# A change to a kernel

A Trainium2 kernel in raw Bass. Each change is traced through the code before it is run; then its result is given, and at the end why.

## The inputs

From the reference program:

~~~python
D_MODEL = 1024
BATCH = 1
SEQ = 256
DEPTH = 1
CHUNK = 64
Q_BLOCK = 128
TOKEN_BLOCK = 128
EPS = 1e-6
SB_HEADS = 8
SB_HEAD_DIM = 64
SB_WIDTH = SB_HEADS * SB_HEAD_DIM
MLA_HEADS = 8
MLA_NOPE_DIM = 64
MLA_ROPE_DIM = 32
MLA_QK_DIM = MLA_NOPE_DIM + MLA_ROPE_DIM
MLA_V_DIM = 64
MLA_Q_RANK = 384
MLA_KV_RANK = 256
MLA_WIDTH = MLA_HEADS * MLA_V_DIM
ROPE_THETA = 10000.0
MIX_WIDTH = SB_WIDTH + MLA_WIDTH
IN_SPLITS = (SB_WIDTH, 2 * SB_WIDTH, 3 * SB_WIDTH,
             3 * SB_WIDTH + MLA_Q_RANK,
             3 * SB_WIDTH + MLA_Q_RANK + MLA_KV_RANK)
IN_PROJ_WIDTH = 3 * SB_WIDTH + MLA_Q_RANK + MLA_KV_RANK + MLA_ROPE_DIM
PEER_HEADS = 8
PEER_N_KEYS = 128
PEER_N_EXPERTS = PEER_N_KEYS * PEER_N_KEYS
PEER_KEY_DIM = 256
PEER_HALF_DIM = PEER_KEY_DIM // 2
PEER_TOPK = 16
DEPTH_2 = 2
GRID_W = 64
CTX_LEN = 256
FOURIER_WIDTH = D_MODEL // 4
FOURIER_GROUPS = 4
FOURIER_GROUP_DIM = FOURIER_WIDTH // FOURIER_GROUPS
DIFF_WIDTH = D_MODEL - FOURIER_WIDTH
def setup_inputs(seed=0):
    out = dict(first_inputs(seed))
    for name, value in second_inputs(seed + 1).items():
        if name != "x":
            out[name + "_2"] = value
    return out
def setup_inputs(seed=0):
    import zlib
    import numpy as np
    out = dict(_drawn_inputs(seed))
    spreads = {}
    factors = {'cq_norm': 5.559,
     'ckv_norm': 3.715,
     'q_norm': 4.879,
     'k_norm': 4.94,
     'sb_out_norm': 4.996,
     'mla_out_norm': 5.003,
     'ffn_norm': 8.0,
     'peer_w_q': 4.932,
     'peer_sub_keys': 4.917,
     'peer_u': 5.431,
     'peer_v': 4.919,
     'mix_norm_g_2': 2.792,
     'ev_lambda_q2_2': 8.0,
     'ev_lambda_k2_2': 8.0,
     'ev_subln_g_2': 25.98,
     'od_pw1_b_2': 43.292,
     'od_dw_b_2': 34.499,
     'od_ln_g_2': 91.336,
     'od_ln_b_2': 200.0,
     'od_pw2_b_2': 156.907,
     'ada_b_2': 3.474,
     'ffn_norm_g_2': 8.0,
     'ev_lambda_q1_2': 6.025,
     'ev_lambda_k1_2': 3.77}
    for name, (base, spread) in spreads.items():
        noise = np.random.default_rng([zlib.crc32(name.encode()), seed]).standard_normal(out[name].shape)
        drawn = base * np.exp(spread * noise) if base else spread * noise
        out[name] = __import__('jax').numpy.asarray(drawn.astype(out[name].dtype))
    for name, factor in factors.items():
        out[name] = (out[name] * factor).astype(out[name].dtype)
    return out
~~~

## The kernel

This version passes the check below. Parts that the changes do not touch are left out, as marked.

~~~python
from contextlib import ExitStack
import numpy as np
import concourse.bass as bass
from concourse import mybir
ALU = mybir.AluOpType
ACT = mybir.ActivationFunctionType
F32 = mybir.dt.float32
F32R = mybir.dt.float32r
I32 = mybir.dt.int32
U32 = mybir.dt.uint32
AX = mybir.AxisListType
P = 128
T = 256
TB = T // P
D = 1024
KC = D // P
EPS = 1e-6
H1 = 8
SBD = 64
# ... lines 20 to 24 left out
H2, VD = 6, 128
S2 = 2 * T
# ... lines 27 to 30 left out
PE_CONV = (3, 4, 5, 6, 7)
# ... lines 32 to 37 left out
NB = 4
LAMBDA_INIT = 0.2
FF_PEEL, FF_UNROLL, FF_LOOPS = 3, 4, 4
GB = 4
ROUND = 12582912.0
SB_ADA = 32
def ada_after(i, part):
    n = 4 * i + 2 * part
    return [("ada", n), ("ada", n + 1)] if n < SB_ADA else []
IN_ORDER = (6, 7, 8, 0, 1, 2, 3, 4, 5)
def plan_tiles():
# ... lines 49 to 57 left out
    t += [("eo", c) for c in range(8)]
    for layer in range(2):
        if layer:
            t += [("pw1", c) for c in range(16)] + [("pw2", c) for c in range(8)]
        for f in range(NF):
            t += [("a", layer, f), ("b", layer, f)]
            if f:
                t.append(("d", layer, f - 1))
        t.append(("d", layer, NF - 1))
    return t
def attention_rounds():
    for i in range(H1 + 4):
# ... lines 70 to 82 stand in the diff
        order += [("rep", c)] + ([("pw1", c + 3)] if c + 3 < KC else [])
        if c > PE_CONV[0]:
            order.append(("conv", c - 1))
    return order + [("rep", PE_CONV[-1]), ("conv", PE_CONV[-2]), ("mean", 0), ("conv", PE_CONV[-1])]
def plan_groups():
    uq, ukv = ([(what, tb, hf) for hf in range(2) for tb in range(TB)] for what in ("uq", "ukv"))
    g = [("lam",), ("norm", 0), ("in", 6), ("in", 7), ("in", 8), ("norm", 1), ("in", 0), ("norm", 2)]
    g += uq + [("in", 1)] + ukv + [("in", 2), ("in", 3), ("in", 4), ("in", 5)]
    for i, new, one, two_, three, four in attention_rounds():
        if three is not None:
            g.append(("pT", three))
        if new is not None:
            g.append(("z", new))
        if one is not None:
            g.append(("t", one))
        if new is not None:
            g.append(("qkT", new))
        if one is not None:
            g.append(("s", one))
        if i == H1 + 3:
            g.append(("norm", 3))
    g += [("norm", 4)] + [("wo", c) for c in range(4)]
    g += [("norm", 5)] + [("pq", c) for c in range(8)]
    g += [("ss", tb, q) for tb in range(TB) for q in range(4)]
    g += [("u", c) for c in range(UT // 2)]
    g += [("rt", 0), ("rt", 1)]
    g += [("u", c) for c in range(UT // 2, UT)]
    g += [("g", c) for c in range(T // GB)]
    g += [("vt", q) for q in range(4)]
    g += [("norm", 6)] + [("q", c) for c in range(3)] + [("f", 0), ("norm", 7)]
    g += [("fy", 0), ("fy", 1), ("fz", 0), ("fw", 0)]
# ... lines 114 to 125 stand in the diff
    g += [(what, c) for what, c in conv_order() if what != "rep"]
    g += [("norm", 10)] + [("pw2", c) for c in range(4)]
    g.append(("norm", 11))
    g += [(x, 1, f) for f in range(NF) for x in ("fa", "fb")]
    g.append(("norm", 12))
    return g
TILES = plan_tiles()
GROUPS = plan_groups()
TILE_NO = {name: n for n, name in enumerate(TILES)}
GROUP_NO = {name: n for n, name in enumerate(GROUPS)}
# ... lines 136 to 163 left out
PARAMS = [("attn_norm", 8), ("cq_norm", 3), ("ckv_norm", 2), ("sb_out_norm", 4), ("mla_out_norm", 4),
          ("ffn_norm", 8), ("ada_b", 96), ("mix_norm_g", 16), ("ffn_norm_g", 16), ("subln", 1),
          ("pw1_b", 16), ("dw_w", PE_CONV[0] * CONV), ("dw_p", len(PE_CONV) * TAPG * 4), ("dw_b", 8), ("ln_g", 8), ("ln_b", 8), ("pw2_b", 8),
          ("final_g", 8), ("cc", 16), ("lambdas", 4), ("q_norm", 96), ("k_norm", 96), ("fw", 128)]
CONSTS = [("ident", 128), ("ones", 128), ("iota", 128), ("ntri", 128), ("nones", 128),
# ... lines 169 to 176 left out
def build(nc, d):
    with ExitStack() as ctx:
        def sb(name, shape, dt=F32):
            return ctx.enter_context(nc.sbuf_tensor(name, shape, dt))
        def sem(name):
            return ctx.enter_context(nc.semaphore(name))
# ... lines 183 to 205 left out
        small = sb("small", [P, 64])
# ... lines 207 to 210 left out
        acc = [ctx.enter_context(nc.psum_tensor(f"acc{i}", [P, 512], F32)) for i in range(4)]
# ... lines 212 to 215 left out
        ident, ones, iota = con("ident"), con("ones"), con("iota")
# ... lines 217 to 234 left out
        kpe = a1["kpe"].rearrange("p (b n) -> p b n", b=TB)
# ... lines 236 to 241 left out
        qt = a1["qt"].rearrange("p (b h e) -> p b h e", b=TB, h=H1)
        kt = a1["kt"].rearrange("p (b h e) -> p b h e", b=TB, h=H1)
        vt = a1["vt"].rearrange("p (b h e) -> p b h e", b=TB, h=H1)
# ... lines 245 to 251 left out
        sc = a2["sc"].rearrange("p (b m n) -> p b m n", b=TB, n=NKEY)
        cand = a2["cand"].rearrange("p (h n) -> p h n", h=PH)
        oh = a2["oh"].rearrange("p (n a) -> p n a", a=TOPK)
        a2r = cut([("s", 256), ("iu", 256), ("i", 256), ("b", 128), ("bu", 128), ("ab", 256), ("au", 256),
                   ("out", TB * 384)], base=J * T // 2 + 12288)
# ... lines 257 to 261 left out
        r_out = a2r["out"].rearrange("p (b q n) -> p b q n", b=TB, q=3)
# ... lines 263 to 266 left out
        a3_spec = ([("cst2", c2n), ("ctx", 2048), ("hc", 2048), ("kall", H2 * S2), ("vall", 4 * H2 * VD),
                  ("qf", H2 * T), ("rot", H2 * T), ("fT", 2 * T), ("Y", TB * 512), ("ZT", 2 * T),
                  ("E0", 2 * S2), ("E1", 2 * S2), ("aT", 4 * T), ("oT", H2 * T), ("osq", H2 * T),
                  ("orn", H2 * T), ("mix2", 2048), ("fs", 2 * T), ("fg", 2 * T)])
        a3, a3_at = cut(a3_spec), offsets(a3_spec)[0]
        hch, hcl = (nc.alloc_sbuf_tensor_at(name, [P, KC, T], F32R, offset=arena_at + 4 * a3_at[place][0])
                    for name, place in (("hch", "ctx"), ("hcl", "osq")))
        c2 = {k: a3["cst2"][:, a:b] for k, (a, b) in c2o.items()}
        ctxT = a3["ctx"].rearrange("p (c t) -> p c t", t=T)
        hc = a3["hc"].rearrange("p (c t) -> p c t", t=T)
        kall = a3["kall"].rearrange("p (h s) -> p h s", h=H2)
        vall = a3["vall"].rearrange("p (s n) -> p s n", s=4)
        qf = a3["qf"].rearrange("p (h t) -> p h t", h=H2)
        rot = a3["rot"].rearrange("p (h t) -> p h t", h=H2)
# ... lines 281 to 288 stand in the diff
        fg = a3["fg"].rearrange("p (b t) -> p b t", b=2)
        a4 = cut([("up", KC * UPW), ("cv", 2048), ("cv2", 2048), ("xc", 2048), ("sig", 512),
                  ("diag", len(PE_CONV) * TAPG * P), ("rep", 2 * 4 * REPW)], base=c2n + 4096)
        upad = a4["up"].rearrange("p (c n) -> p c n", c=KC)
        cv = a4["cv"].rearrange("p (c t) -> p c t", t=T)
        cv2 = a4["cv2"].rearrange("p (c t) -> p c t", t=T)
        xc = a4["xc"].rearrange("p (c t) -> p c t", t=T)
# ... lines 296 to 337 left out
        ada_used = sem("ada_used")
        rows_copied = sem("rows_copied")
        columns_made = sem("columns_made")
        ada_ready = sem("ada_ready")
        x_added = sem("x_added")
        v_by_act, v_by_dve = sem("v_by_act"), sem("v_by_dve")
        rotated = sem("rotated")
# ... lines 345 to 353 stand in the diff
        final = sem("final")
        o_done, o_moved = sem("o_done"), sem("o_moved")
        mo_done, mo_moved = sem("mo_done"), sem("mo_moved")
        latent_weights = sem("latent_weights")
        gates = sem("gates")
        padded = sem("padded")
        diagonals = sem("diagonals")
# ... lines 361 to 366 left out
        def split_high(n, it=None, per=0):
# ... lines 368 to 372 left out
            nc.scalar.activation(wh[:, q % 2, :], ring[:, s, :], ACT.Copy).then_inc(high_ready, 1)
# ... lines 374 to 388 left out
        def full(eng, name):
            b = GROUP_NO[name] % NB
            if name in LAST_TILE:
                used(eng, LAST_TILE[name])
            else:
                eng.wait_ge(bank_full[b], bank_fills(name))
            return psr[b]
        def drains(ins, name):
            return ins.then_inc(bank_drained[GROUP_NO[name] % NB], 1)
        def drained(eng, name):
            b, u = use(GROUP_NO[name], NB)
            eng.wait_ge(bank_drained[b], u + 1)
# ... lines 401 to 408 left out
            def do(self, ins):
                ins.then_inc(self.s, 1)
                self.n += 1
                self.eng.wait_ge(self.s, self.n)
# ... lines 413 to 479 left out
        def _(pe):
            mm = nc.tensor.matmul
            g_at = [0]
            def bank(name):
                assert GROUPS[g_at[0]] == name, (GROUPS[g_at[0]], name)
                b, u = use(g_at[0], NB)
                g_at[0] += 1
                if u:
                    pe.wait_ge(bank_drained[b], u)
                return psr[b]
            def fills(ins, name):
                ins.then_inc(bank_full[GROUP_NO[name] % NB], 1)
# ... lines 492 to 576 left out
            def columns(pair):
                pe.wait_ge(rows_copied, pair + 1)
                for m in range(2):
                    n = 4 * pair + 2 * m
                    last = mm(acc[0][:, n:n + 2], rows[:, pair % 2, m * P:(m + 1) * P], con("sel"), start=True, stop=True,
                              skip_group_check=True)
# ... lines 583 to 628 left out
            def log_sums(hd):
                ps = bank(("t", hd))
                pe.wait_ge(fails, hd + 1)
# ... lines 632 to 639 left out
            for i, new, one, two_, three, four in attention_rounds():
# ... lines 641 to 676 left out
                if four is not None:
# ... lines 678 to 680 left out
                    outputs(acc[3], lambda tb: vt[:, tb, four, :], two["PT"][:, four % 2, :], four).then_inc(mo_done, 1)
# ... lines 682 to 733 left out
            def expert_out(it=None, first=False):
                for j in range(KC):
# ... lines 736 to 739 left out
                    def products(act_part, weights, start=False, stop=False):
                        for tb in range(TB):
                            for half in range(2):
                                last = mm(acc[2 * tb + half][:, :], act_part[:, j, tb * P:(tb + 1) * P],
                                          weights[:, w, half * 512:(half + 1) * 512], start=start, stop=stop,
                                          skip_group_check=True)
# ... lines 746 to 770 left out
            for tb in range(TB):
                ps = bank(("fy", tb))
                for n, m in enumerate(("dc", "ds")):
                    for c in range(2):
                        last = mm(ps[:, (2 * n + c) * P:(2 * n + c + 1) * P], fT[:, c, tb * P:(tb + 1) * P], c2[m],
                                  start=True, stop=True)
                fills(last, ("fy", tb))
            ps = bank(("fz", 0))
            drained(pe, ("fy", 0))
            drained(pe, ("fy", 1))
            for c in range(2):
                for n, m in enumerate(("ct", "nst")):
                    for tb in range(TB):
                        last = mm(ps[:, c * T:(c + 1) * T], Y[:, tb, (2 * n + c) * P:(2 * n + c + 1) * P],
                                  c2[m][:, tb * T:(tb + 1) * T], start=(n + tb == 0), stop=(n + tb == 2))
            fills(last, ("fz", 0))
            ps = bank(("fw", 0))
            drained(pe, ("fz", 0))
            fw = par("fw").rearrange("p (c n) -> p c n", c=2)
            for g in range(4):
                r, c = 64 * (g % 2), g // 2
                last = mm(ps[r:r + 64, c * T:(c + 1) * T], fw[r:r + 64, c, :], ZT[r:r + 64, c, :],
                          start=True, stop=True)
            fills(last, ("fw", 0))
# ... lines 795 to 797 left out
            banks = [(what, parts, bank((what, "B"))) for what, parts in (("v2", h_parts), ("vc", hc_parts))]
            split_tokens([TILE_NO["ev", m] for m in range(2)], 256,
                         [(ps[:, tb * T:(tb + 1) * T], what, parts, tb) for what, parts, ps in banks for tb in range(TB)])
            split_tokens([TILE_NO["ev", 2 + m] for m in range(4)], 512,
                         [(acc[2 * s + tb][:, :], (s, tb), parts, tb) for s, parts in enumerate((hc_parts, h_parts))
                          for tb in range(TB)])
            pe.wait_ge(rotated, 2)
            for what, i in diff_order():
                hd, tb = i // 2, i % 2
                if what == "s2":
                    for c in range(2):
                        ps = bank(("s2", i, c))
# ... lines 810 to 836 stand in the diff
                fills(features(ps, "eo", c, mix2), ("eo", c))
            def ffn(layer):
                per = 3 * FF_UNROLL
                def up(what, f, it, turn=None):
                    n = TILE_NO[what, layer, f]
                    b, ub = use(GROUP_NO["f" + what, layer, f], NB)
                    pe.wait_ge(bank_drained[b], at(it, 2 * FF_UNROLL, lambda g: g // NB, GROUP_NO["f" + what, layer, f]))
                    split_product(n, [(psr[b][:, 0:T], chunk(k), *h_parts(k)) for k in range(KC)], (0,), it=it, per=per, turn=turn)
                def down(f, it):
                    q = NF * layer + f
                    pe.wait_ge(fg_low, q + 1 if it is None else it * FF_UNROLL + (q + 1))
                    split_product(TILE_NO["d", layer, f],
                                  [(acc[c // 2][:, (c % 2) * T:(c % 2 + 1) * T], chunk(c), fgh[:, f % 2, :], fgl[:, f % 2, :])
# ... lines 850 to 862 left out
            def replicas(c):
                n = PE_CONV.index(c)
                drained(pe, ("pw1", c))
                for b in range(4):
                    if n:
                        pe.wait_ge(rep_moved, 4 * (n - 1) + b + 1)
                    for r in range(4):
                        last = mm(acc[b][32 * r:32 * r + 32, 0:REPW], ident[:, 32 * b:32 * b + 32],
                                  upad[:, c, r:r + REPW], start=True, stop=True, skip_group_check=True)
                    last.then_inc(rep_made, 1)
            def packed_conv(c):
                n = PE_CONV.index(c)
                ps = bank(("conv", c))
                pe.wait_ge(rep_moved, 4 * (n + 1))
                for k in range(TAPG):
                    for b in range(4):
                        last = mm(ps[32 * b:32 * b + 32, 0:T], diag[:, n, k, 32 * b:32 * b + 32],
                                  rep[:, n % 2, b, 4 * k:4 * k + T], start=(k == 0), stop=(k == TAPG - 1),
                                  skip_group_check=True)
                fills(last, ("conv", c))
# ... lines 883 to 909 left out
        def _(act):
            st = Steps(act, act_step)
            A = nc.scalar.activation
            def norm(k, src, n, waits, prev=None, piece_ready=None):
# ... lines 914 to 920 left out
                for q in range((n + 1) // 2):
# ... lines 922 to 924 left out
                    A(sq[:, c0 * T:c1 * T], src[:, c0:c1, :], ACT.Square).then_inc(squares, 1)
            def added(n, step=1):
                return lambda q: act.wait_ge(x_added, n + step * (q + 1))
            def rootof(k):
                drained(act, ("norm", k))
                A(rms[:, :], ms[:, :], ACT.Sqrt).then_inc(root, 1)
# ... lines 931 to 939 left out
            drains(A(small[:, 2:4], ps[:, 0:2], ACT.Exp), ("lam",))
            def h_highs(k, turn):
                for q in range(4):
# ... lines 943 to 946 left out
                    A(hh[:, 2 * q:2 * q + 2, :], h[:, 2 * q:2 * q + 2, :], ACT.Copy).then_inc(h_high, 1)
# ... lines 948 to 955 left out
            def latent_ready(what):
                for hf in range(2):
                    for tb in range(TB):
# ... lines 959 to 961 left out
                        else:
                            kv = ps[:, :].rearrange("p (h e) -> p h e", h=4)
                            A(kt[:, tb, 4 * hf:4 * hf + 4, 0:NOPE], kv[:, :, 0:NOPE], ACT.Copy).then_inc(act_step, 1)
                            st.n += 1
                            ins = A(vt[:, tb, 4 * hf:4 * hf + 4, :], kv[:, :, NOPE:2 * NOPE], ACT.Copy)
                        drains(ins, (what, tb, hf))
            def head_roots(n):
                act.wait_ge(head_ms, n + 1)
                A(small[:, 24 + 16 * n:40 + 16 * n], small[:, 8:24], ACT.Sqrt).then_inc(head_root, 1)
            def copy_rows(tiles):
                if tiles:
# ... lines 973 to 977 left out
                    A(rows[:, pair % 2, :], a[:, 0:2 * P], ACT.Copy).then_inc(rows_copied, 1)
            h_highs(0, 0)
            for c in IN_ORDER:
# ... lines 981 to 992 left out
                elif c == 7:
                    A(cq[:, 2, :], ps[:, 0:T], ACT.Copy).then_inc(act_step, 1)
                    st.n += 1
                    ins = A(ckv[:, 0, :], ps[:, T:2 * T], ACT.Copy)
                else:
                    A(ckv[:, 1, :], ps[:, 0:T], ACT.Copy).then_inc(act_step, 1)
                    st.n += 1
                    ins = A(kpe[:, :, :], ps[:, T:T + 64].rearrange("p (b n) -> p b n", b=TB), ACT.Copy)
                drains(ins, ("in", c))
# ... lines 1002 to 1018 left out
            for i, new, one, two_, three, four in attention_rounds():
                if two_ is not None:
                    drained(act, ("t", two_))
                    A(two["dd"][:, two_ % 2, :], two["la"][:, two_ % 2, :], ACT.Exp).then_inc(weights_in, 1)
# ... lines 1023 to 1033 left out
                    drains(ins, ("s", two_))
                if three is not None:
# ... lines 1036 to 1038 left out
                    drains(A(two["PT"][:, three % 2, :], ps[:, 0:ATT], ACT.Copy), ("pT", three))
# ... lines 1040 to 1049 left out
                if new is not None:
                    ps = full(act, ("qkT", new))
                    drains(A(qkT[0:QKD, new, :], ps[0:QKD, :], ACT.Copy), ("qkT", new))
                if three is not None and three % 2:
                    act.wait_ge(o_done, three + 1)
                    A(sbT[:, three // 2, :], acc[1][:, 0:T], ACT.Copy).then_inc(o_moved, 1)
# ... lines 1056 to 1059 left out
                if four is not None and four % 2:
                    act.wait_ge(mo_done, four + 1)
                    A(mlaT[:, four // 2, :], acc[3][:, 0:T], ACT.Copy).then_inc(mo_moved, 1)
# ... lines 1063 to 1070 left out
            for c in range(8):
                highs_after(("pq", 2 * c), ("pq", 2 * c + 1))
                ps = full(act, ("pq", c))
                drains(A(qT[:, 2 * c:2 * c + 2, :], ps[:, :], ACT.Copy), ("pq", c))
            split_high(TILE_NO["u", 0])
            split_high(TILE_NO["u", 1])
            for tb in range(TB):
                for q in range(4):
                    ps = full(act, ("ss", tb, q))
                    drains(A(sc[:, tb, 4 * q:4 * q + 4, :], ps[:, :].rearrange("p (m n) -> p m n", n=NKEY), ACT.Copy),
                           ("ss", tb, q))
            g0, t0 = GROUP_NO["u", 0], TILE_NO["u", 0]
            def activate(it=None, last=0):
                for i in range(NB):
# ... lines 1085 to 1091 left out
                    part = arena[:, at_:at_ + 512] if it is None else arena[:, bass.ds(at_, 512)]
                    A(part, psr[b][:, :], ACT.Gelu).then_inc(bank_drained[b], 1)
            turns = UT // NB
            for tb, (lo, hi) in enumerate(((0, 3), (3, turns // 2))):
# ... lines 1096 to 1098 left out
                A(r_b[:, :, :], r_b[:, :, :], ACT.Exp).then_inc(router_exp, 1)
            for n in range(2):
                ps = full(act, ("rt", n))
                A(rT[:, 3, n * P:(n + 1) * P], ps[:, 2 * P:3 * P], ACT.Copy, scale=-1.0)
                drains(A(rT[:, 0:3, n * P:(n + 1) * P], ps[:, 0:3 * P].rearrange("p (q t) -> p q t", q=3), ACT.Copy),
# ... lines 1104 to 1107 left out
            def weigh(g_no):
# ... lines 1109 to 1112 left out
                A(row, iota, ACT.Abs, scale=-1.0, bias=rT[:, 0, t:t + 1]).then_inc(distances, 1)
                act.wait_ge(distances, g_no + 1)
                A(row, row, ACT.Relu, scale=rT[:, 3, t:t + 1], bias=rT[:, 2, t:t + 1]).then_inc(rows_by_act, 1)
# ... lines 1116 to 1124 left out
            def c_highs(j, it=None):
                a = j * T if it is None else it * (KC * T) + j * T
                part = arena[:, a:a + T] if it is None else arena[:, bass.ds(a, T)]
                A(hh[:, j % KC, :], part, ACT.Copy).then_inc(c_high, 1)
# ... lines 1129 to 1144 left out
            for half in range(2):
                A(vtok[:, half, :], acc[half][:, :], ACT.Copy).then_inc(v_by_act, 1)
# ... lines 1147 to 1150 left out
            for c in range(3):
                highs_after(("eq", 2 * c), ("eq", 2 * c + 1))
                ps = full(act, ("q", c))
                drains(A(qf[:, 2 * c:2 * c + 2, :], ps[:, :].rearrange("p (h t) -> p h t", h=2), ACT.Copy), ("q", c))
# ... lines 1155 to 1158 left out
            drains(A(fT[:, :, :], ps[:, :].rearrange("p (h t) -> p h t", h=2), ACT.Copy), ("f", 0))
            rootof(7)
            for tb in range(TB):
                ps = full(act, ("fy", tb))
                drains(A(Y[:, tb, :], ps[:, :], ACT.Copy), ("fy", tb))
            act.wait_ge(normed, 8)
            A(hch[:, :, :], hc, ACT.Copy).then_inc(hc_high, 1)
            ps = full(act, ("fz", 0))
            drains(A(ZT[:, :, :], ps[:, :].rearrange("p (h t) -> p h t", h=2), ACT.Copy), ("fz", 0))
            ps = full(act, ("fw", 0))
            drains(A(mix2[:, 6:8, :], ps[:, :].rearrange("p (h t) -> p h t", h=2), ACT.Copy), ("fw", 0))
            for c in range(3):
                highs_after(("ek", 2 * c), ("ek", 2 * c + 1))
                ps = full(act, ("k", c))
                drains(A(kall[:, 2 * c:2 * c + 2, T:S2], ps[:, :].rearrange("p (h t) -> p h t", h=2), ACT.Copy), ("k", c))
                ps = full(act, ("kc", c))
                drains(A(kall[:, 2 * c:2 * c + 2, 0:T], ps[:, :].rearrange("p (h t) -> p h t", h=2), ACT.Copy), ("kc", c))
            highs_after(("ev", 0), ("ev", 1))
            for what, s in (("v2", 2), ("vc", 0)):
                ps = full(act, (what, "B"))
                drains(A(vall[:, s:s + 2, 512:768], ps[:, :].rearrange("p (b n) -> p b n", b=2), ACT.Copy), (what, "B"))
            highs_after(("ev", 2), ("ev", 3))
# ... lines 1181 to 1216 stand in the diff
                    n = TILE_NO[name] + 2
                    if n <= TILE_NO["d", layer, NF - 1]:
                        split_high(n, it, per)
                def step(f, it=None):
                    b = GROUP_NO["fa", layer, f] % NB
                    ahead(("a", layer, f), it)
                    used(act, TILE_NO["a", layer, f], it, per)
                    A(fs[:, f % 2, :], psr[b][:, 0:T], ACT.Silu).then_inc(bank_drained[b], 1)
# ... lines 1225 to 1229 left out
                    A(fgh[:, f % 2, :], fg[:, f % 2, :], ACT.Copy).then_inc(fg_high, 1)
# ... lines 1231 to 1233 left out
            norm(8, x[:, :, :], KC, [], prev=("norm", 7), piece_ready=lambda q: drained(act, ("eo", q)))
# ... lines 1235 to 1249 left out
            def replicas(c):
# ... lines 1251 to 1253 left out
                for b in range(4):
                    act.wait_ge(rep_made, 4 * n + b + 1)
                    A(rep[:, n % 2, b, :], acc[b][:, 0:REPW], ACT.Copy).then_inc(rep_moved, 1)
            for what, c in conv_order():
                if what == "pw1":
                    gate_of(c)
                elif what == "rep":
                    replicas(c)
                elif what == "conv":
                    ps = full(act, ("conv", c))
                    drains(A(cv[:, c, :], ps[:, 0:T], ACT.Identity, bias=par("dw_b")[:, c:c + 1]), ("conv", c))
# ... lines 1265 to 1280 left out
        def _(dve):
            V = nc.vector
            st = Steps(dve, dve_step)
            TT, TS, STT = V.tensor_tensor, V.tensor_scalar, V.scalar_tensor_tensor
            def norm(k, n=D):
                ps = full(dve, ("norm", k))
                drains(TS(ms[:, :], ps[:, 0:T], 1.0 / n, EPS, ALU.mult, ALU.add), ("norm", k))
# ... lines 1288 to 1310 left out
            def h_lows(turn):
                for q in range(4):
                    dve.wait_ge(h_high, 4 * turn + q + 1)
                    part = slice(2 * q, 2 * q + 2)
                    TT(hl[:, part, :], h[:, part, :], hh[:, part, :], ALU.subtract).then_inc(h_low, 1)
# ... lines 1316 to 1320 left out
            TT(small[0:64, 0:2], lam[0:64, 0:4:2], lam[0:64, 1:4:2], ALU.mult).then_inc(lam_in, 1)
# ... lines 1322 to 1330 left out
            subln = small[:, 6:7]
# ... lines 1332 to 1354 left out
            for n, (src, gname) in enumerate(((qt, "q_norm"), (kt, "k_norm"))):
                what = ("uq", "ukv")[n]
                for tb in range(TB):
                    for hf in range(2):
                        drained(dve, (what, tb, hf))
# ... lines 1360 to 1367 left out
                TS(hm, hm, 1.0 / QKD, EPS, ALU.mult, ALU.add).then_inc(head_ms, 1)
# ... lines 1369 to 1373 left out
                sn, cs = (sc_[:, q, :, :].unsqueeze(2).broadcast_to([P, TB, H1, 16]) for q in range(2))
# ... lines 1375 to 1379 left out
                TT(x2, rm[:, 2, :, :, :], rm[:, 3, :, :, :], ALU.add).then_inc(qk_ready, 1)
            for i, new, one, two_, three, four in attention_rounds():
                if two_ is not None:
# ... lines 1383 to 1385 left out
                    TT(two["pa"][:, two_ % 2, :], two["dd"][:, two_ % 2, :], mask, ALU.mult).then_inc(sb_probs, 1)
# ... lines 1387 to 1391 left out
                    TS(e[:, P:ATT], e[:, P:ATT], sm(b, 7), None, ALU.mult).then_inc(probs, 1)
                if one is not None:
                    ps = full(dve, ("t", one))
                    drained(dve, ("z", one))
                    drains(TT(two["la"][:, one % 2, :], ps[:, 0:ATT], two["dd"][:, one % 2, :], ALU.add), ("t", one))
                if new is not None:
# ... lines 1398 to 1403 left out
                    TT(two["spm"][:, b, :], sp_, mask, ALU.mult).then_inc(fails, 1)
                    drains(TT(two["dd"][:, b, :], ps[:, 0:ATT], sp_, ALU.subtract), ("z", new))
                if one is not None:
# ... lines 1407 to 1411 left out
                    TS(stat[:, b, 2:4], stat[:, b, 0:2], -QKD ** -0.5, None, ALU.mult).then_inc(neg_max, 1)
# ... lines 1413 to 1416 left out
            for c in range(4):
                ps = full(dve, ("wo", c))
                xs = x[:, 2 * c:2 * c + 2, :]
                drains(TT(xs, ps[:, :].rearrange("p (c t) -> p c t", c=2), xs, ALU.add), ("wo", c))
# ... lines 1421 to 1440 left out
            for tb in range(TB):
# ... lines 1442 to 1465 left out
                TT(r_out[:, tb, 2, :].rearrange("p (h k) -> p h k", h=PH), r_b[:, :, :],
                   small[:, 48:56].unsqueeze(2).broadcast_to([P, PH, TOPK]), ALU.mult).then_inc(routed, 1)
            def modulations():
                dve.wait_ge(columns_made, NADA // 2)
                ada_b = par("ada_b")
                TT(ada[:, :, :], acc[0][:, 0:2 * NADA].rearrange("p (n c) -> p n c", c=2),
                   ada_b.unsqueeze(2).broadcast_to([P, NADA, 2]), ALU.add).then_inc(ada_ready, 1)
# ... lines 1473 to 1483 left out
            def rows_of(t, b):
                TS(oneA[:, b, 0, :], iota, rT[:, 0, bass.ds(t, 1)], rT[:, 2, bass.ds(t, 1)], ALU.is_equal, ALU.mult)
                TT(oneB[:, b, :, :], iota.unsqueeze(1).broadcast_to([P, GB, P]),
                   rT[:, 1, bass.ds(t, GB)].unsqueeze(2).broadcast_to([P, GB, P]), ALU.is_equal).then_inc(rows_by_dve, 1)
            def onto(it, i):
                b = (GROUP_NO["g", 0] + i) % NB
                dve.wait_ge(bank_full[b], it + bank_fills(("g", i)))
                part = act_out[:, :, bass.ds(it * (NB * GB) + i * GB, GB)]
# ... lines 1492 to 1507 left out
            def c_lows(j, it=None):
                a = j * T if it is None else it * (KC * T) + j * T
                part = arena[:, a:a + T] if it is None else arena[:, bass.ds(a, T)]
                dve.wait_ge(c_high, j + 1 if it is None else it * KC + (j + 1))
                TT(hl[:, j % KC, :], part, hh[:, j % KC, :], ALU.subtract).then_inc(c_low, 1)
# ... lines 1513 to 1527 left out
            for half in range(2):
                V.tensor_copy(vtok[:, 2 + half, :], acc[2 + half][:, :]).then_inc(v_by_dve, 1)
            for q in range(4):
                ps = full(dve, ("vt", q))
                xs = x[:, 2 * q:2 * q + 2, :]
                drains(TT(xs, ps[:, :].rearrange("p (c t) -> p c t", c=2), xs, ALU.add), ("vt", q))
# ... lines 1534 to 1540 left out
            for n in range(2):
                for c in range(3):
                    drained(dve, ("qk"[n], c))
                src = (qf, kall[:, :, T:S2])[n]
                for r in range(0, P, 64):
                    V.tensor_copy(rot[r:r + 32, :, :], src[r + 32:r + 64, :, :])
                    ins = V.tensor_copy(rot[r + 32:r + 64, :, :], src[r:r + 32, :, :])
                st.do(ins)
                TT(rot[:, :, :], rot[:, :, :], c2["sin"].unsqueeze(1).broadcast_to([P, H2, T]), ALU.mult)
                st.do(TT(src, src, c2["cos"].unsqueeze(1).broadcast_to([P, H2, T]), ALU.mult))
                ins = TT(src, src, rot[:, :, :], ALU.add)
                ins.then_inc(rotated, 1)
                dve.wait_ge(rotated, n + 1)
            for i in range(2 * H2 + 1):
                if i < 2 * H2:
                    b = i % 2
                    for c in range(2):
                        ps = full(dve, ("s2", i, c))
                        ins = V.reduce_max(sm(b, c), ps[:, :], AX.X)
                    st.do(ins)
                    TS(stat[:, b, 2:4], stat[:, b, 0:2], -SBD ** -0.5, None, ALU.mult).then_inc(neg_max2, 1)
                if i >= 1:
                    n = i - 1
                    b = n % 2
                    drained(dve, ("s2", n, 0))
# ... lines 1566 to 1585 stand in the diff
                    f = 2 * c + m
                    ins = STT(out=x[:, f, :], in0=ps[:, m * T:(m + 1) * T], scalar=mod(0, 2)[:, f:f + 1],
                              in1=x[:, f, :], op0=ALU.mult, op1=ALU.add)
                drains(ins, ("eo", c))
            def ffn(layer):
                per = 3 * FF_UNROLL
                def step(f, it=None):
                    ga, gb = GROUP_NO["fa", layer, f], GROUP_NO["fb", layer, f]
# ... lines 1594 to 1598 left out
                    TT(fg[:, f % 2, :], psr[bb][:, 0:T], fs[:, f % 2, :], ALU.mult).then_inc(bank_drained[bb], 1)
# ... lines 1600 to 1603 left out
                    TT(fgl[:, f % 2, :], fg[:, f % 2, :], fgh[:, f % 2, :], ALU.subtract).then_inc(fg_low, 1)
# ... lines 1605 to 1607 left out
                for f in range(KC):
                    STT(out=x[:, f, :], in0=acc[f // 2][:, (f % 2) * T:(f % 2 + 1) * T],
                        scalar=mod(layer, 5)[:, f:f + 1], in1=x[:, f, :], op0=ALU.mult, op1=ALU.add)\
                        .then_inc(x_added, 1)
            norm(8)
            drained(dve, ("eo", 3))
# ... lines 1614 to 1622 left out
            def gate(c):
                ps = full(dve, ("pw1", c))
                dve.wait_ge(gates, c + 1)
                drains(STT(out=upad[:, c, PADL:PADL + T], in0=ps[:, 0:T], scalar=pb[:, 2 * c:2 * c + 1],
                           in1=csig[:, c % 2, :], op0=ALU.add, op1=ALU.mult), ("pw1", c))
            chunks = range(PE_CONV[0])
            def convolve(k0, k1):
                n = len(chunks)
                with dve.Fori(k0, k1) as k:
                    for i, c in enumerate(chunks):
                        dve.wait_ge(dve_step, k * n + (st.n + i - k0 * n - n + 1))
                        STT(out=cv[:, c, :], in0=upad[:, c, bass.ds(k, T)], scalar=dw[:, bass.ds(k + c * CONV, 1)],
                            in1=cv[:, c, :], op0=ALU.mult, op1=ALU.add).then_inc(dve_step, 1)
# ... lines 1636 to 1638 left out
            for c in chunks:
                drained(dve, ("pw1", c))
                TS(cv[:, c, :], upad[:, c, 0:T], dw[:, c * CONV:c * CONV + 1], par("dw_b")[:, c:c + 1],
                   ALU.mult, ALU.add).then_inc(dve_step, 1)
# ... lines 1643 to 1651 left out
            drains(TS(ms[:, :], ps[:, 0:T], 1.0 / D, None, ALU.mult), ("mean", 0))
# ... lines 1653 to 1671 left out
            for c in range(4):
# ... lines 1673 to 1677 left out
                drains(ins, ("pw2", c))
            for c in range(4):
                drained(dve, ("pw2", c))
                xs = x[:, 2 * c:2 * c + 2, :]
                TT(xs, xs, cv2[:, 2 * c:2 * c + 2, :], ALU.add).then_inc(x_added, 1)
# ... lines 1683 to 1691 left out
        def _(pool):
# ... lines 1693 to 1714 left out
            pool.dma_start(a3["cst2"], d["consts2"]).then_inc(late_loaded, 16)
            pool.dma_start(a3["ctx"], d["ctx"]).then_inc(late_loaded, 16)
# ... lines 1717 to 1720 left out
            drained(pool, ("eo", 3))
            dw = par("dw_p").rearrange("p (c n) -> p c n", c=len(PE_CONV))
            pieces = [(i, k) for i in range(len(PE_CONV)) for k in range(2)]
# ... lines 1724 to 1841 left out
~~~

## The check

Each version is built for the chip and then run in the instruction-level simulator with its race detector on. The run must end, and the outputs must be finite and agree with the reference within bounds. A version can fail by a data race, a semaphore race, a deadlock, NaN or inf, wrong values, a read of memory that it has not written, or a refusal by the build. The simulator fills memory that was never written with NaN and refuses most reads of bytes that still belong to an earlier tile.

## Change 1, to the kernel above

~~~diff
--- before.py
+++ after.py
@@ -70,13 +70,15 @@
         yield i, (i if i < H1 else None), (i - 1 if 1 <= i <= H1 else None), (i - 2 if 2 <= i < H1 + 2 else None),\
             (i - 3 if 3 <= i < H1 + 3 else None), (i - 4 if i >= 4 else None)
 def diff_order():
-    for i in range(2 * H2 + 3):
+    for i in range(2 * H2 + 5):
         if i < 2 * H2:
             yield "s2", i
         if 2 <= i < 2 * H2 + 2:
             yield "aT", i - 2
-        if i >= 3 and i % 2 == 0:
+        if i % 2 == 0 and 4 <= i < 2 * H2 + 3:
             yield "o2", (i - 4) // 2
+        if i % 2 == 0 and i >= 6:
+            yield "sums", (i - 6) // 2
 def conv_order():
     order = [("pw1", c) for c in range(PE_CONV[0] + 3)]
     for c in PE_CONV[:-1]:
@@ -114,12 +116,8 @@
     for c in range(3):
         g += [("k", c), ("kc", c)]
     g += [("v2", "B"), ("vc", "B")]
-    for what, i in diff_order():
-        if what == "s2":
-            g += [("s2", i, 0), ("s2", i, 1)]
-        else:
-            g.append((what, i))
-    g += [("sn", p) for p in range(3)] + [("eo", c) for c in range(4)]
+    g += [("s2", i, c) for i in range(2 * H2) for c in range(2)]
+    g += [("rt2", p) for p in range(3)] + [("eo", c) for c in range(4)]
     g.append(("norm", 8))
     g += [(x, 0, f) for f in range(NF) for x in ("fa", "fb")]
     g.append(("norm", 9))
@@ -281,8 +279,11 @@
         fT = a3["fT"].rearrange("p (c t) -> p c t", c=2)
         Y = a3["Y"].rearrange("p (b n) -> p b n", b=TB)
         ZT = a3["ZT"].rearrange("p (c t) -> p c t", c=2)
-        E01 = [a3[k].rearrange("p (b s) -> p b s", b=2) for k in ("E0", "E1")]
-        aT = a3["aT"].rearrange("p (s t) -> p s t", s=4)
+        E01 = [[a3[k][:, b * S2:(b + 1) * S2] for b in range(2)] + [a3[last]]
+               for k, last in (("E0", "fs"), ("E1", "fg"))]
+        aT = [a3["aT"].rearrange("p (s t) -> p s t", s=4), a3["rot"][:, 0:4 * T].rearrange("p (s t) -> p s t", s=4)]
+        osq = a3["osq"].rearrange("p (h t) -> p h t", h=H2)
+        roots = a3["orn"].rearrange("p (n t) -> p n t", t=P)
         oT = a3["oT"].rearrange("p (h t) -> p h t", h=H2)
         mix2 = a3["mix2"].rearrange("p (c t) -> p c t", t=T)
         fs = a3["fs"].rearrange("p (b t) -> p b t", b=2)
@@ -345,9 +346,9 @@
         values_in = sem("values_in")
         neg_max2 = sem("neg_max2")
         diff_probs = sem("diff_probs")
-        o_squares = sem("o_squares")
-        o_root = sem("o_root")
-        mixed2 = sem("mixed2")
+        aT_made, aT_moved = sem("aT_made"), sem("aT_moved")
+        o2_made, o2_moved = sem("o2_made"), sem("o2_moved")
+        o_summed, o_means, o_root, o_spread = sem("o_summed"), sem("o_means"), sem("o_root"), sem("o_spread")
         conv_sum = sem("conv_sum")
         centred = sem("centred")
         silued = sem("silued")
@@ -810,27 +811,35 @@
                         fills(mm(ps[:, :], qf[64 * c:64 * c + 64, hd, tb * P:(tb + 1) * P],
                                  kall[64 * c:64 * c + 64, hd, :], start=True, stop=True), ("s2", i, c))
                 elif what == "aT":
-                    ps = bank(("aT", i))
+                    if i == 0:
+                        pe.wait_ge(values_in, 4)
+                    if i >= 2:
+                        pe.wait_ge(aT_moved, i - 1)
                     pe.wait_ge(diff_probs, i + 1)
                     for s in range(4):
-                        last = nc.tensor.transpose(ps[:, s * P:(s + 1) * P], E01[0][:, i % 2, s * P:(s + 1) * P],
-                                                   ident)
-                    fills(last, ("aT", i))
+                        last = nc.tensor.transpose(acc[i % 2][:, s * P:(s + 1) * P], E01[0][i % 3][:, s * P:(s + 1) * P], ident)
+                    last.then_inc(aT_made, 1)
+                elif what == "o2":
+                    if i:
+                        pe.wait_ge(o2_moved, i)
+                    pe.wait_ge(aT_moved, 2 * i + 2)
+                    for s in range(4):
+                        last = mm(acc[2][:, 0:T], vall[:, s, i * VD:(i + 1) * VD], aT[i % 2][:, s, :],
+                                  start=(s == 0), stop=(s == 3), skip_group_check=True)
+                    last.then_inc(o2_made, 1)
                 else:
-                    ps = bank(("o2", i))
-                    drained(pe, ("aT", 2 * i))
-                    drained(pe, ("aT", 2 * i + 1))
-                    if i == 0:
-                        pe.wait_ge(values_in, 4)
-                    for s in range(4):
-                        last = mm(ps[:, 0:T], vall[:, s, i * VD:(i + 1) * VD], aT[:, s, :],
-                                  start=(s == 0), stop=(s == 3))
-                    fills(last, ("o2", i))
+                    pe.wait_ge(o2_moved, i + 1)
+                    for tb in range(TB):
+                        n = 2 * (2 * i + tb)
+                        last = mm(acc[3][:, n:n + 2], osq[:, i, tb * P:(tb + 1) * P], ones[:, 0:2], start=True, stop=True,
+                                  skip_group_check=True)
+                    last.then_inc(o_summed, 1)
             for p_ in range(3):
-                ps = bank(("sn", p_))
-                pe.wait_ge(o_squares, p_ + 1)
-                fills(mm(ps[:, :], ones, a3["osq"][:, p_ * 512:(p_ + 1) * 512], start=True, stop=True), ("sn", p_))
-            pe.wait_ge(mixed2, 3)
+                ps = bank(("rt2", p_))
+                pe.wait_ge(o_spread, p_ + 1)
+                fills(mm(ps[:, :], ones, a3["orn"][:, p_ * 512:(p_ + 1) * 512], start=True, stop=True), ("rt2", p_))
+            for p_ in range(3):
+                drained(pe, ("rt2", p_))
             drained(pe, ("fw", 0))
             for c in range(4):
                 ps = bank(("eo", c))
@@ -1181,36 +1190,31 @@
             used(act, TILE_NO["ev", 5])
             for s in range(4):
                 A(vall[:, s, 0:512], acc[s][:, :], ACT.Copy).then_inc(values_in, 1)
-            for i in range(2 * H2 + 3):
-                if i < 2 * H2:
+            for what, i in diff_order():
+                if what == "s2":
                     b = i % 2
                     act.wait_ge(neg_max2, i + 1)
                     for c in range(2):
                         ps = full(act, ("s2", i, c))
-                        if i >= 2 and c == 0:
-                            full(act, ("aT", i - 2))
-                            act.wait_ge(diff_probs, i - 1)
-                        drains(A(E01[c][:, b, :], ps[:, :], ACT.Exp, scale=SBD ** -0.5,
+                        if i >= 3 and c == 0:
+                            act.wait_ge(aT_made, i - 2)
+                            act.wait_ge(diff_probs, i - 2)
+                        drains(A(E01[c][i % 3], ps[:, :], ACT.Exp, scale=SBD ** -0.5,
                                  bias=sm(b, 2 + c), accum_out=sm(b, 4 + c)), ("s2", i, c))
-                if 2 <= i < 2 * H2 + 2:
-                    n = i - 2
-                    ps = full(act, ("aT", n))
-                    if n >= 2:
-                        full(act, ("o2", n // 2 - 1))
-                    drains(A(aT[:, :, (n % 2) * P:(n % 2 + 1) * P], ps[:, :].rearrange("p (s t) -> p s t", s=4),
-                             ACT.Copy), ("aT", n))
-                if i >= 3 and i % 2 == 0:
-                    hd = (i - 4) // 2
-                    ps = full(act, ("o2", hd))
-                    drains(A(oT[:, hd, :], ps[:, 0:T], ACT.Copy), ("o2", hd))
-            drained(act, ("o2", H2 - 1))
-            drained(act, ("o2", H2 - 2))
-            pieces = [slice(p_ * 512, (p_ + 1) * 512) for p_ in range(3)]
-            for piece in pieces:
-                A(a3["osq"][:, piece], a3["oT"][:, piece], ACT.Square).then_inc(o_squares, 1)
-            for p_, piece in enumerate(pieces):
-                drained(act, ("sn", p_))
-                A(a3["orn"][:, piece], a3["osq"][:, piece], ACT.Sqrt).then_inc(o_root, 1)
+                    if i == 2 * H2 - 1:
+                        nc.scalar.preload_act_table_set("sqrt_and_others")
+                elif what == "aT":
+                    act.wait_ge(aT_made, i + 1)
+                    if i >= 4:
+                        act.wait_ge(o2_made, i // 2 - 1)
+                    A(aT[i // 2 % 2][:, :, (i % 2) * P:(i % 2 + 1) * P],
+                      acc[i % 2][:, :].rearrange("p (s t) -> p s t", s=4), ACT.Copy).then_inc(aT_moved, 1)
+                elif what == "o2":
+                    act.wait_ge(o2_made, i + 1)
+                    A(osq[:, i, :], acc[2][:, 0:T], ACT.Square)
+                    A(oT[:, i, :], acc[2][:, 0:T], ACT.Copy).then_inc(o2_moved, 1)
+            act.wait_ge(o_means, 1)
+            A(small[:, 20:32], small[:, 8:20], ACT.Sqrt).then_inc(o_root, 1)
             def ffn(layer):
                 per = 3 * FF_UNROLL
                 def ahead(name, it):
@@ -1566,20 +1570,23 @@
                     drained(dve, ("s2", n, 1))
                     st.do(V.reciprocal(stat[:, b, 6:8], stat[:, b, 4:6]))
                     st.do(TT(sm(b, 7), sm(b, 7), lam_s, ALU.mult))
-                    e0, e1 = E01[0][:, b, :], E01[1][:, b, :]
+                    e0, e1 = E01[0][n % 3], E01[1][n % 3]
                     st.do(TS(e1, e1, sm(b, 7), None, ALU.mult))
                     STT(out=e0, in0=e0, scalar=sm(b, 6), in1=e1, op0=ALU.mult, op1=ALU.subtract)\
                         .then_inc(diff_probs, 1)
+            dve.wait_ge(o_summed, H2)
+            TS(small[:, 8:20], acc[3][:, 0:4 * H2:2], 1.0 / VD, EPS, ALU.mult, ALU.add).then_inc(o_means, 1)
+            dve.wait_ge(o_root, 1)
+            st.do(V.reciprocal(small[:, 20:32], small[:, 20:32]))
             for p_ in range(3):
-                ps = full(dve, ("sn", p_))
-                drains(TS(a3["osq"][:, p_ * 512:(p_ + 1) * 512], ps[:, :], 1.0 / VD, EPS, ALU.mult, ALU.add),
-                       ("sn", p_))
+                part = slice(4 * p_, 4 * p_ + 4)
+                TT(roots[:, part, :], ident.unsqueeze(1).broadcast_to([P, 4, P]),
+                   small[:, 20 + 4 * p_:24 + 4 * p_].unsqueeze(2).broadcast_to([P, 4, P]), ALU.mult).then_inc(o_spread, 1)
             for p_ in range(3):
                 piece = slice(p_ * 512, (p_ + 1) * 512)
-                dve.wait_ge(o_root, p_ + 1)
-                st.do(V.reciprocal(a3["orn"][:, piece], a3["orn"][:, piece]))
-                STT(out=a3["mix2"][:, piece], in0=a3["oT"][:, piece], scalar=subln, in1=a3["orn"][:, piece],
-                    op0=ALU.mult, op1=ALU.mult).then_inc(mixed2, 1)
+                ps = full(dve, ("rt2", p_))
+                drains(STT(out=a3["mix2"][:, piece], in0=a3["oT"][:, piece], scalar=subln, in1=ps[:, :],
+                           op0=ALU.mult, op1=ALU.mult), ("rt2", p_))
             for c in range(4):
                 ps = full(dve, ("eo", c))
                 for m in range(2):
~~~

### Trace

1. The hunks in order.
- `diff_order`: the range grows to 17, `o2` is bounded, and a new kind `sums` appears.
- `GROUPS`: `aT`, `o2` and `sn` leave the rotating banks. 24 `s2` groups stay, then 3 `rt2`, then `eo`.
- Buffers: `E01` becomes three slots per map, the third in `fs`/`fg`. `aT` becomes two buffers, the second in `rot`. `osq` and `roots` become views of `osq` and `orn`.
- Semaphores: three removed, eight added.
- PE: transposes go to `acc[0/1]`, `o2` to `acc[2]`, sums to `acc[3]`, then `rt2`.
- ACT: new waits, a table preload, Square and Copy out of `acc[2]`, and one Sqrt on 12 columns of `small`.
- DVE: slot `n % 3`, means from `acc[3]`, reciprocal, diagonal spread, and the final STT from PSUM.

2. Order by hand, H2 = 6.
- i = 0, 1: s2 0, s2 1. i = 2: s2 2, aT 0. i = 4: s2 4, aT 2, o2 0. i = 6: s2 6, aT 4, o2 1, sums 0.
- i = 13: aT 11. i = 14: o2 5, sums 4. i = 15: nothing. i = 16: sums 5.
- The bound `4 <= i < 15` gives o2 0..5, and `i >= 6` gives sums 0..5. Only `s2` calls `bank`, with c innermost, which matches the list comprehension. The assertion in `bank` holds through `rt2` and `eo`.

3. Do later banks shift? 21 groups go and 3 come, so numbers move by 18 and banks by 2. Users take the bank from `GROUP_NO[...] % NB` and the count from `use`, and the ffn loop takes both from `GROUP_NO`. A loop trip holds 8 groups, a multiple of NB, so the shift is carried consistently. `bank_fills` is left out.

4. Are the three E slots safe? ACT at i writes slot i % 3, last used by i-3.
- Readers of i-3 are the transposes (`aT_made` ≥ i-2) and the DVE STT (`diff_probs` ≥ i-2). Both are waited for at `i >= 3 and c == 0`.
- At i = 3: `aT_made` 1, `diff_probs` 1. At i = 11: 9 and 9, covering item 8, slot 2.
- Sizes: `E0` holds 2*S2 = 1024, and `fs` holds 2*T = 512 = S2.

5. The old wait `diff_probs >= i - 1` also protected `sm(b, 4 + c)`, which still has two copies. Could ACT at i overwrite sums that DVE still reads for i-2? ACT also waits `neg_max2, i + 1`. DVE issues that increment in its trip i, after trip i-1, which handled n = i-2. The reciprocal reading `stat[:, b, 4:6]` is under `st.do`, so DVE waited for its completion before moving on. The STT reads `sm(b, 6)` and the e slots, which ACT at i does not touch. `stat[:, b, 2:4]` is rewritten by DVE at i after `drained(dve, ("s2", i-2, ...))`. The narrower wait leaves no hole.

6. `acc[0]`/`acc[1]`: ACT's copies into `vall` read all four acc tensors, and `pe.wait_ge(values_in, 4)` comes before aT 0, ahead of every new acc write. aT i reuses the bank of i-2 and waits `aT_moved >= i-1`, which counts 0..i-2. For i = 2: 1; i = 11: 10.

7. The aT buffers: head h uses `aT[h % 2]`, and aT i uses `aT[i // 2 % 2]`. aT 4 overwrites head 0 and waits `o2_made >= 1`; aT 10 waits 4, head 3. PE o2 i waits `aT_moved >= 2i+2`: 2 first, 12 last. The second buffer needs 1024 of the 1536 words of `rot`. Its last readers are DVE rotations, finished before `rotated` 2, which PE awaits before s2 0; ACT reaches it through `aT_made`.

8. `acc[2]`: o2 i waits `o2_moved >= i`. ACT issues Square without an increment, then Copy with one. The Trainium skill's PSUM page calls the ScalarE queue strict FIFO. The Copy's completion therefore stands for both, and the kernel uses the same shape on `rT`. PE sums i waits `o2_moved >= i+1`.

9. `osq` bytes: `hcl` is placed at `osq` and spans 2048 words, so it covers `osq` and 512 words of `orn`. Its reads are `hc_parts` matmuls, issued before s2 0. The first Square follows `o2_made` 1, and PE matmuls complete in program order. DVE writes `orn` after `o_summed` 6. Both are ordered.

10. Deadlock? PE step 6: s2 6 needs s2 4 drained; aT 4 needs `aT_moved` 3 and `diff_probs` 5; o2 1 needs `o2_moved` 1 and `aT_moved` 4; sums 0 needs `o2_moved` 1.
- ACT supplies `aT_moved` 4 in step 5 and `o2_moved` 1 in step 4. DVE supplies `diff_probs` 5 in trip 5, needing s2 5 full and s2 4 drained.
- ACT step 6: s2 6 needs `aT_made` 4 and `diff_probs` 4; aT 4 needs `o2_made` 1; o2 1 needs `o2_made` 2. All point backwards or to PE's same step.
- Tail: aT 11 at 13, o2 5 at 14 with `aT_moved` 12, sums 5 at 16 with `o2_moved` 6. No cycle forms.

11. Arithmetic of the sums: lhsT is `osq[:, i, tb block]` (features by tokens), rhs two columns of ones, giving token sums at column 2*(2i+tb), highest 22..23. Each is a single start/stop matmul. By the PSUM page `first_mm` clears bits, not data, so earlier columns survive. `acc[3][:, 0:24:2]` reads 12 written columns, index 2i+tb.

12. `small`: columns 8..31 are used. `small[:, 8:24]` and `24 + 16 * n` were already overwritten by head norms after lambda was formed, so values surviving until here must lie elsewhere; `subln` is column 6. ACT's Sqrt waits `o_means`, DVE's reciprocal waits `o_root`, and `st.do` orders it before the TT.

13. Spread: `roots` is 12 by 128. Slice n holds ident times root n, so ones^T times it repeats root[t] over partitions at column n*128+t. `oT` column is i*256 + tb*128 + t, the same index. The formula stays sum/VD + EPS, sqrt, reciprocal. `rt2` p waits `o_spread` p+1.

14. The final STT has one PSUM tensor, `ps`; `oT` is in SBUF and reached DVE through `o_summed` 6, after `o2_moved` 6. The drain increment sits on the STT writing `mix2`, and PE waits for all three `drained` before eo. This replaces `mixed2`. Columns 6..7 of `mix2` stay under `("fw", 0)`.

15. Reuse afterwards: `fs` and `fg` held item 11. Its transposes precede eo on PE, and ACT's first `fs` write waits for a later PE tile. In the FFN DVE writes `fg`; its last reader before that, DVE's STT of item 11, is covered by DVE's wait for `o_summed` 6, since PE waited `diff_probs` 12 before aT 11. `acc` was emptied: 12 moved, `o2_moved` 6, means before `rt2`.

16. Preload: it follows the last Exp at i = 11. Later functions are Copy, Square and Sqrt; the Trainium skill's ScalarE page says cheap functions are in every set. The method itself is not shown elsewhere in the printed lines. The transposes into acc lack `skip_group_check`. Whether an earlier acc group was left open lies in unprinted lines.

17. No fault was found. The riskiest access is ACT's `accum_out=sm(b, 4 + c)` with the shortened `diff_probs` wait, closed by `act.wait_ge(neg_max2, i + 1)` with DVE's `st.do` on the reciprocal. The remaining risk is the group check and unprinted names. The forecast is that this version passes.

Verdict before the run: it passes the check (chance of passing: 84 in 100).

### Result

The version passed the check. It also gave the right result on a Trainium2 chip.

## Why change 1 passed

A near version failed with a data race:

~~~text
PsumBankConflict: PSUM bank conflict (core 0): Activation READ(acc2) and the earlier PE WRITE(acc2) both use PSUM bank 6, partitions 0-31, and nothing orders them: the earlier instruction is PE instruction #7602 and engine Activation is only synchronized with PE instructions through #7600.
Prior Instruction I-5362 :  PE Matmult out=[dt.float32@acc2_set+262:[[512, 128], [1, 2]]] in=[dt.float32@cst_set+128:[[1074, 128], [1, 2]], dt.float32@arena_set+22144:[[32768, 128], [1, 128]]] start_tensor_calc=True stop_tensor_calc=True tile_size=(128, 128) tile_position=(0, 0)  update:S[o_summed]++1
[cut]
~~~

From that version to this one (the hunks that bear on the fault; 3 others are left out):

~~~diff
--- before.py
+++ after.py
@@ -822,9 +821,9 @@
                     last.then_inc(aT_made, 1)
                 elif what == "o2":
-                    if i >= 2:
-                        pe.wait_ge(o2_moved, i - 1)
+                    if i:
+                        pe.wait_ge(o2_moved, i)
                     pe.wait_ge(aT_moved, 2 * i + 2)
                     for s in range(4):
-                        last = mm(acc[2 + i % 2][:, 0:T], vall[:, s, i * VD:(i + 1) * VD], aT[i % 2][:, s, :],
+                        last = mm(acc[2][:, 0:T], vall[:, s, i * VD:(i + 1) * VD], aT[i % 2][:, s, :],
                                   start=(s == 0), stop=(s == 3), skip_group_check=True)
                     last.then_inc(o2_made, 1)
@@ -832,6 +831,6 @@
                     pe.wait_ge(o2_moved, i + 1)
                     for tb in range(TB):
-                        n = T + 2 * (2 * i + tb)
-                        last = mm(acc[2][:, n:n + 2], osq[:, i, tb * P:(tb + 1) * P], ones[:, 0:2], start=True, stop=True,
+                        n = 2 * (2 * i + tb)
+                        last = mm(acc[3][:, n:n + 2], osq[:, i, tb * P:(tb + 1) * P], ones[:, 0:2], start=True, stop=True,
                                   skip_group_check=True)
                     last.then_inc(o_summed, 1)
@@ -1212,6 +1212,6 @@
                 elif what == "o2":
                     act.wait_ge(o2_made, i + 1)
-                    A(osq[:, i, :], acc[2 + i % 2][:, 0:T], ACT.Square)
-                    A(oT[:, i, :], acc[2 + i % 2][:, 0:T], ACT.Copy).then_inc(o2_moved, 1)
+                    A(osq[:, i, :], acc[2][:, 0:T], ACT.Square)
+                    A(oT[:, i, :], acc[2][:, 0:T], ACT.Copy).then_inc(o2_moved, 1)
             act.wait_ge(o_means, 1)
             A(small[:, 20:32], small[:, 8:20], ACT.Sqrt).then_inc(o_root, 1)
@@ -1576,5 +1576,5 @@
                         .then_inc(diff_probs, 1)
             dve.wait_ge(o_summed, H2)
-            TS(small[:, 8:20], acc[2][:, T:T + 4 * H2:2], 1.0 / VD, EPS, ALU.mult, ALU.add).then_inc(o_means, 1)
+            TS(small[:, 8:20], acc[3][:, 0:4 * H2:2], 1.0 / VD, EPS, ALU.mult, ALU.add).then_inc(o_means, 1)
             dve.wait_ge(o_root, 1)
             st.do(V.reciprocal(small[:, 20:32], small[:, 20:32]))
~~~

The place that could most easily have broken is the head sums, which PE issues while ACT still empties the next head's output. In the round with `o2` 2 and `sums` 1, PE waits only `o2_moved` >= 2, so ACT may still be reading head 2.

This version puts the sums in `acc[3][:, n:n + 2]` and the head output in `acc[2][:, 0:T]`. Of these two, ACT reads only `acc[2]` then, and PE's next write there waits `pe.wait_ge(o2_moved, i)`. DVE reads `acc[3]` only after `dve.wait_ge(o_summed, H2)`. ACT's earlier read of `acc[3]` into `vall` is closed by `pe.wait_ge(values_in, 4)`.

The near version wrote sums to `acc[2]` from column T. Its message names a PE write at `acc2_set+262` with `S[o_summed]++1`: 262 is 256 + 6, so i = 1, tb = 1. ACT's READ of `acc2` was ordered only through PE #7600, and the write is #7602. The read is likely that of `o2` 2, since even heads used `acc[2]`; the message does not name the ACT instruction.

The rule, from the message and the PSUM skill page, is that two engines need order per bank and 32-partition quadrant, even at disjoint columns. The page says such a collision on trn2 raises an error and spoils reads. The near version on a chip: not run.

The trace in hindsight. The forecast was right. Steps 8 and 11 came nearest to deciding it: they place the head output in `acc[2]` under `o2_moved` >= i and the sums in `acc[3]`. Neither asks whether ACT reads the sums' bank during `sums`, and step 17 ranks the `accum_out` slot as riskiest instead.



Step 12 guessed that surviving values of `small` "must lie elsewhere". Step 3 left `bank_fills` unread, and step 16 left open the group check and the preload method. Step 16 also took Square to be in the loaded set, though the page's list of cheap functions does not name it. The pass shows that the check accepts the transposes and the preload call and that no value was spoiled; the chip run also gave the right result with this preload.

To carry over. When small matmul results are moved out of rotating banks into a fixed accumulator, check for every round that no other engine can still be accessing that bank and quadrant, whatever the columns; a wait for the previous head does not cover the read of the current one.
